# A change to a kernel

A Trainium2 kernel in Tile. Each change is traced through the code before it is run; then its result is given, and at the end why.

## The inputs

From the reference program:

~~~python
D_MODEL = 2048
BATCH = 1
SEQ = 256
DEPTH = 2
N_HEADS = 16
HEAD_DIM = 128
N_KV_HEADS = 4
Q_GROUP = N_HEADS // N_KV_HEADS
ATT_WIDTH = N_HEADS * HEAD_DIM
KV_WIDTH = N_KV_HEADS * HEAD_DIM
MOBA_BLOCK = 256
MOBA_TOPK = 3
Q_CHUNK = 128
SWA_WINDOW = 128
SWA_BLOCK = 128
NUM_BUCKETS = 32
MAX_DISTANCE = 128
D_FF = 5504
CONV_WIDTH = 3
N_A_LAYERS = DEPTH // 2
N_B_LAYERS = DEPTH - N_A_LAYERS
ALPHA = (2.0 * DEPTH) ** 0.25
BETA = (8.0 * DEPTH) ** -0.25
LN_EPS = 1e-5
NEG = -1e30
kernel_name = "yoco_moba_swa_convffn_deepnorm"
_drawn_inputs = setup_inputs
def setup_inputs(seed: int = 0) -> dict:
    key = jax.random.key(seed)
    ks = jax.random.split(key, 16)
    f32 = jnp.float32
    nrm = lambda k, shape, s: jax.random.normal(k, shape, f32) * s
    x = nrm(ks[0], (BATCH, SEQ, D_MODEL), 1.0)
    rel_bias = nrm(ks[1], (NUM_BUCKETS, N_HEADS), 0.5)
    qkv_scale = jnp.concatenate([jnp.ones((2 * ATT_WIDTH,), f32), jnp.full((ATT_WIDTH,), BETA, f32)])
    moba_w_qkv = nrm(ks[2], (N_A_LAYERS, D_MODEL, 3 * ATT_WIDTH), D_MODEL ** -0.5) * qkv_scale
    moba_w_o = nrm(ks[3], (N_A_LAYERS, ATT_WIDTH, D_MODEL), BETA * ATT_WIDTH ** -0.5)
    kv_scale = jnp.concatenate([jnp.ones((KV_WIDTH,), f32), jnp.full((KV_WIDTH,), BETA, f32)])
    swa_w_kv = nrm(ks[4], (D_MODEL, 2 * KV_WIDTH), D_MODEL ** -0.5) * kv_scale
    swa_w_q = nrm(ks[5], (N_B_LAYERS, D_MODEL, ATT_WIDTH), D_MODEL ** -0.5)
    swa_sinks = nrm(ks[6], (N_B_LAYERS, N_HEADS), 1.0)
    swa_w_o = nrm(ks[7], (N_B_LAYERS, ATT_WIDTH, D_MODEL), BETA * ATT_WIDTH ** -0.5)
    ffn_w_up = nrm(ks[8], (DEPTH, D_MODEL, 2 * D_FF), D_MODEL ** -0.5)
    ffn_conv_w = nrm(ks[9], (DEPTH, CONV_WIDTH, 2 * D_FF), CONV_WIDTH ** -0.5)
    ffn_conv_b = nrm(ks[10], (DEPTH, 2 * D_FF), 0.01)
    ffn_w_down = nrm(ks[11], (DEPTH, D_FF, D_MODEL), BETA * D_FF ** -0.5)
    ln_g = 1.0 + nrm(ks[12], (DEPTH, 2, D_MODEL), 0.02)
    ln_b = nrm(ks[13], (DEPTH, 2, D_MODEL), 0.02)
    return {"x": x, "rel_bias": rel_bias, "moba_w_qkv": moba_w_qkv, "moba_w_o": moba_w_o,
            "swa_w_kv": swa_w_kv, "swa_w_q": swa_w_q, "swa_sinks": swa_sinks, "swa_w_o": swa_w_o,
            "ffn_w_up": ffn_w_up, "ffn_conv_w": ffn_conv_w, "ffn_conv_b": ffn_conv_b,
            "ffn_w_down": ffn_w_down, "ln_g": ln_g, "ln_b": ln_b}
def setup_inputs(seed=0):
    import zlib
    import numpy as np
    out = dict(_drawn_inputs(seed))
    spreads = {}
    factors = {'swa_sinks': 25.728, 'ffn_conv_b': 8.0, 'rel_bias': 2.822, 'swa_w_q': 2.747}
    for name, (base, spread) in spreads.items():
        noise = np.random.default_rng([zlib.crc32(name.encode()), seed]).standard_normal(out[name].shape)
        drawn = base * np.exp(spread * noise) if base else spread * noise
        out[name] = __import__('jax').numpy.asarray(drawn.astype(out[name].dtype))
    for name, factor in factors.items():
        out[name] = (out[name] * factor).astype(out[name].dtype)
    return out
~~~

## The kernel

This version passes the check below. Parts that the changes do not touch are left out, as marked.

~~~python
import math
from contextlib import ExitStack
from itertools import cycle
import numpy as np
import concourse.bass as bass
import concourse.tile as tile
from concourse import mybir
from concourse.masks import make_identity
from concourse._compat import with_exitstack
F32 = mybir.dt.float32
F32R = mybir.dt.float32r
AF = mybir.ActivationFunctionType
ALU = mybir.AluOpType
AX = mybir.AxisListType
P = 128
T = 256
D = 2048
KB = D // P
NH = 16
KVH = 4
GRP = NH // KVH
DFF = 5504
FT = DFF // P
NCH = D // 512
NBUCKET = 32
MAXD = 128
SWA = 128
ALPHA = math.sqrt(2.0)
EPS = 1e-5
NEG = -1e30
SCALE = P ** -0.5
UL = 384
RAW_FIRST = 5
RAW_BUFS = 7
DMA_SCRATCH = 4096
HALF_BUFS = 4
AHEAD = HALF_BUFS - 1
HW = 1024
SHIFT = 8
PAD = 64
LINE = 8
SPARE = 4
WARM = 18
MEASURE = ((36, 38), (4, 3))
ENDING = 4
COLS = 2 * (((0, 4), (4, 8), (8, 12), (12, 16)),)
WINDOW_BLOCKS = 2 * (HALF_BUFS + SPARE)
WINDOW = WINDOW_BLOCKS // 2
OPENING = 4
TURNS = 12
TWO_ORDER = [(k, c) for k in range(12) for c in range(2)] + [(k, c) for c in range(2) for k in range(12, KB)]
QUADS = ((14, 12, 6, 6), (14, 12, 6, 0))
LEAD = ((4, 1), (4, 1))
TRAIL = (11, 4)
WO_LEAD = [(k, c) for c in range(2) for k in range(8, 12)] + [(k, 0) for k in range(12, 14)]
WO_MID = [(14, 0), (15, 0)]
WO_LAST = [(k, 1) for k in range(12, 16)]
S_EARLY = 8
S_DIRECT = 2
S_HELD = 2
SUM_AT = {3: 0, 1: 1, 2: 2, 4: 3}
TWO_QUADS = ((0, 1, 2, 4, 5, 6, 3), (5, 4, 0, 1, 2, 3))
SUMS_AHEAD = (0, 1)
SUMS_AT = {8: 0, 9: 1, 10: 2, 11: 3, 12: 4, 13: 5}
QUAD_LIST = [(l, n, j) for l in range(2) for n in range(4) for j in range(QUADS[l][n] // 2)]
DOWN_QUADS = [[q for q in QUAD_LIST if q[0] == l and q[1] < 2] for l in range(2)]
WO_QUADS = [[(l, 2, j) for j in range(QUADS[l][2] // 2)] for l in range(2)]
def quad_halves(l, n):
    if n >= 2:
        return wo_halves(QUADS[l][n])
    q = QUADS[l][n]
    plain = [(k, c) for c in range(2) for k in range(2 * q, FT)]
    two = lambda *b: ("w", *b, *(plain.pop(0) for _ in range(2 - len(b))))
    order = [two() for _ in range(LEAD[l][n])]
    tight = max(q - (len(plain) - (n * (WINDOW_BLOCKS + 2 * TRAIL[l]) or 6)) // 2, 0)
    for i, j in enumerate(j for j in TWO_QUADS[n] if 2 * j < q):
        for x in range(2):
            a, b = (4 * j + 2 * x, 0), (4 * j + 2 * x + 1, 0)
            sums = [("t", j, 2 * x), ("t", j, 2 * x + 1)]
            if i < tight - (0 if x else q // 2):
                order += [sums[0], two(a, b), sums[1]]
            else:
                order += [sums[0], two(a), sums[1], two(b)]
        order.append(two((4 * j + 1, 1), (4 * j + 3, 1)))
    return order + [two() for _ in range(len(plain) // 2)]
def wo_halves(q):
    halves = lambda bs: [("w", *bs[i:i + 2]) for i in range(0, len(bs), 2)]
    if q == 6:
        order = halves([(2 * p + 1, c) for c in range(2) for p in range(q)] + [(12, 0), (13, 0)])
        for i, j in enumerate((2, 0, 1)):
            t = [("t", j, x) for x in range(4)]
            order += t[:2] + halves([(4 * j, 0), (4 * j + 2, 0)]) + t[2:] + (halves(WO_MID) if i == 0 else [])
# ... lines 93 to 97 left out
    order = halves(WO_LEAD)
    sums, others = [("t", j, i) for j in range(len(q) // 2) for i in range(4)], halves(mid)
    while sums:
        order += [sums.pop(0)] + others[:1]
        others = others[1:]
    return order + others + halves(WO_LAST)
def raw_halves(l, n):
    return [h[1:] for h in quad_halves(l, n) if h[0] == "w"]
@with_exitstack
def trunk(ctx: ExitStack, tc: tile.TileContext, wst, wq, xT_in, x_in, relb, umask, sinks, conv_in, ln_g, ln_b, out):
    nc = tc.nc
    ctx.enter_context(tc.manual_schedule())
    const = ctx.enter_context(tc.tile_pool(name="const", bufs=1))
    stat = ctx.enter_context(tc.tile_pool(name="stat", bufs=4))
    big = ctx.enter_context(tc.tile_pool(name="big", bufs=1))
    wpool = ctx.enter_context(tc.tile_pool(name="wpool", bufs=RAW_BUFS))
    spool = ctx.enter_context(tc.tile_pool(name="spool", bufs=HALF_BUFS))
    psum = ctx.enter_context(tc.tile_pool(name="psum", bufs=4, space=bass.MemoryType.PSUM))
    dram = ctx.enter_context(tc.tile_pool(name="dram", bufs=1, space=bass.MemoryType.DRAM))
    gbp = ctx.enter_context(tc.tile_pool(name="gbp", bufs=1))
    tsum = {q: dram.tile([4, P, HW], F32, name=f"t{i}") for i, q in enumerate(QUAD_LIST)}
    source, used = [], iter(range(wst.shape[0]))
    def next_halves(width, shift=0):
        return [(wst[next(used)], shift) for _ in range(width * D // (P * HW))]
    def next_quads(l, n):
        return [(tsum[l, n, h[1]][h[2]] if h[0] == "t" else wst[next(used)], 0) for h in quad_halves(l, n)]
    for l, width in enumerate((D, KVH * P)):
        if QUADS[l][3]:
            source += next_halves(D // 2) + next_halves(D, SHIFT) + next_quads(l, 3) + next_halves(D, SHIFT)
        else:
            source += next_halves(width) + next_halves((2 * D, KVH * P + D)[l], SHIFT)
        source += next_quads(l, 2) + next_halves(D // 2) if QUADS[l][2] else next_halves(D)
        source += next_halves(2 * DFF, SHIFT) + next_quads(l, 0) + next_quads(l, 1)
    source, shifts = zip(*source)
# ... lines 132 to 135 left out
    def pieces(u):
        return (slice(0, HW // 2), slice(HW // 2, HW)) if u < RAW_FIRST else (slice(0, HW),)
    def load_weights(behind=None):
        u = todo["load"]
        if u < n_halves:
            raws[u] = wpool.tile([P, HW], F32, name="raw")
            for j, c in enumerate(pieces(u)):
                nc.sync.dma_start(raws[u][:, c], source[u][:, c])
                if behind:
                    behind(j)
            todo["load"] += 1
    def home(tile, j):
        return [tile[:, k:k + 2, :].rearrange("p a b -> p (a b)") for k in (4 * j, 4 * j + 2)]
    def high_upto(i, behind=None):
        while todo["high"] <= min(i, n_halves - 1):
# ... lines 151 to 153 left out
            else:
                wh = spool.tile([P, HW], F32R, name="wh")
                wl = spool.tile([P, HW + PAD], F32R, name="wl")[:, shifts[s]:shifts[s] + HW]
# ... lines 157 to 164 left out
    def low_piece(s, c):
        wh, wl = placed[s]
        nc.vector.tensor_tensor(out=wl[:, c], in0=raws[s][:, c], in1=wh[:, c].bitcast(F32), op=ALU.subtract)
    def split_upto(i, behind=None):
        while todo["low"] <= min(i, n_halves - 1):
            s = todo["low"]
            high_upto(s, behind)
            if len(pieces(s)) == 1:
                low_piece(s, slice(0, HW))
            placed.pop(s)
            raws.pop(s)
            load_weights()
            todo["low"] += 1
    slot = {"now": 0}
    before, behind, between_splits, ahead_of_splits = {}, {}, [], {}
    def at(n, f, *a, first=False):
        fs = before.setdefault(slot["now"] + n, [])
        fs.insert(0 if first else len(fs), (f, a))
    def soon(n, f, *a):
        ahead_of_splits.setdefault(slot["now"] + n, []).append((f, a))
    def pe_at(n, f, *a):
        behind.setdefault(slot["now"] + n, []).append((f, a))
    def run(agenda):
        for n in sorted(n for n in agenda if n <= slot["now"]):
            for f, a in agenda.pop(n):
                f(*a)
    def step():
        run(behind)
        slot["now"] += 1
# ... lines 194 to 207 left out
    big.tile([P, LINE], F32, name="gap")
    xT = big.tile([P, KB, 2 * T], F32R, name="xT")
    res = big.tile([P, 2, D], F32, name="res")
    st = big.tile([P, NH, 2 * T], F32R, name="st")
    def load_input():
        xc = res.rearrange("p t (a c) -> p (t a) c", c=T)
        def load_x(k, n=2, queue=nc.sync):
            queue.dma_start(xc[:, k:k + n], xT_in[:, k:k + n, :])
        def split_x(k, n=2):
            ks = slice(k, k + n)
            nc.scalar.activation(xT[:, ks, 0:T], xc[:, ks], AF.Copy)
            nc.vector.tensor_tensor(out=xT[:, ks, T:2 * T], in0=xc[:, ks], in1=xT[:, ks, 0:T].bitcast(F32),
                                    op=ALU.subtract)
# ... lines 221 to 237 left out
    def load_residual(t):
        nc.sync.dma_start(res[:, t, :], x_in[t * P:(t + 1) * P, :])
    for t in range(2):
        at(84 + 6 * t, load_residual, t)
    ident = const.tile([P, P], F32, name="ident")
    make_identity(nc, ident)
    warm = psum.tile([P, 512], F32, name="at")
    for _ in range(WARM):
        nc.tensor.transpose(warm[:, 0:P], ident, ident)
    few = const.tile([P, 56], F32, name="few")
# ... lines 248 to 253 left out
    sk = const.tile([P, NH], F32, name="sk")
    nsk = const.tile([P, NH], F32, name="nsk")
    def load_sinks():
        nc.sync.dma_start(sk, bass.AP(tensor=sinks.tensor, offset=sinks.offset, ap=[[0, P], [1, NH]]))
    at(98, load_sinks)
    def sum_weights(q, i):
        w, t = wq[QUAD_LIST.index(q)], tsum[q]
        def add(o, a):
            nc.gpsimd.dma_start(o, a, accum_op=ALU.add, max_dma_last_dim=8 * HW)
        if i < 4:
            nc.sync.dma_start(t[i], w[(0, 1, 1, 2)[i]])
        elif i < 6:
            add(t[i - 4], w[3])
        else:
            add(t[i - 4], t[(0, 2)[i - 6]])
    def plan_sums(quads, n0, period):
        for j, q in enumerate(quads):
            for i, m in ((0, 0), (1, 2), (4, 4), (2, 5), (5, 6), (3, 8), (6, 9), (7, 13)):
                at(n0 + int(j * period + m), sum_weights, q, i)
    def sums_at_end(q):
        for n, i in enumerate((0, 1, 4, 2, 5, 3, 6, 7)):
            at(1 + n, sum_weights, q, i)
    def load_bias(bias, l, h0, h1):
        (nc.gpsimd if l else nc.sync).dma_start(bias[:, h0:h1, :], relb[:, h0:h1, :])
    def mask_bias(bias, mask, h0, h1):
        b = bias[:, h0:h1, :]
        nc.vector.scalar_tensor_tensor(b, b, 1 / SCALE, mask.to_broadcast([P, h1 - h0, 2 * P]), op0=ALU.mult, op1=ALU.add)
    def cols(w, j):
        return w[:, j * P:(j + 1) * P]
    def ws_unit(acc):
        o = acc[:, 0:T]
        def high(wh, k, j, stop=False):
            nc.tensor.matmul(acc, cols(wh, j), xT[:, k, :], start=(k == 0), stop=stop)
        def low(wl, k, j):
            nc.tensor.matmul(o, cols(wl, j), xT[:, k, 0:T], start=False, stop=False)
# ... lines 289 to 303 left out
        def row(n, first):
            o, moving = (acc[:, 0:T], slice(0, T)) if n else (acc, slice(0, 2 * T))
            for k in range(KB):
                nc.tensor.matmul(o, cols(pair[k // 8][n], k % 8), xT[:, k, moving], start=(first and k == 0),
                                 stop=(not first and k == KB - 1), skip_group_check=True)
# ... lines 309 to 319 left out
        def high(u, t, ks):
            part = lambda a: a.rearrange("p (s t c) -> p s t c", s=2, t=2)[:, :, t, :]
            for k in ks:
                nc.tensor.matmul(part(accs[u]), cols(pair[u][k // 8][0], k % 8), part(xT[:, k, :]),
                                 start=(t == 0 and k == 0), stop=False)
# ... lines 325 to 340 left out
        def __init__(self, src, nk):
            self.src, self.nk, self.half, self.pos = src, nk, None, 0
        def block(self, ahead=AHEAD):
            if self.pos % 2 == 0:
                self.half = take(ahead)
            j = self.pos % 2
            self.pos += 1
            return [w[:, j * 512:(j + 1) * 512] for w in self.half]
        def mm(self, acc, k, t, wh, wl, first=0):
            sh = self.src(k)[:, t * P:(t + 1) * P]
            sl = self.src(k)[:, T + t * P:T + (t + 1) * P]
            nc.tensor.matmul(acc, sh, wh, start=(k == first), stop=False)
            nc.tensor.matmul(acc, sh, wl, start=False, stop=False)
            nc.tensor.matmul(acc, sl, wh, start=False, stop=(k == self.nk - 1))
# ... lines 355 to 390 left out
    def acc_tile():
        return psum.tile([P, 512], F32, name="acc")
    def minus(out, a, b):
        nc.vector.tensor_tensor(out=out, in0=a, in1=b, op=ALU.subtract)
    def by_block(a):
        return a.rearrange("p (a b) -> p a b", b=P)
    def four_sums(f, out):
        nc.vector.tensor_tensor(out=by_block(out[:, 0:T]), in0=by_block(f[:, 0, :]), in1=f[:, :, P:T], op=ALU.subtract)
        s = lambda i: out[:, i * P:(i + 1) * P]
        minus(s(2), s(1), f[:, 0, 0:P])
        nc.vector.tensor_tensor(out=s(3), in0=f[:, 1, 0:P], in1=s(2), op=ALU.add)
    def pair_sums(y, f, sm, a, b):
        def whole():
            z = y.bitcast(F32)
            nc.vector.tensor_tensor(out=f, in0=z[:, :, 0:T], in1=z[:, :, T:2 * T], op=ALU.add)
        def combine():
            four_sums(f, sm)
        return whole, combine, lambda: split_four(sm, a, b)
    def split_four(sm, a, b):
        nc.scalar.activation(a, by_block(sm), AF.Copy)
        minus(b, by_block(sm), a.bitcast(F32))
    def scale_shift():
        return [gbp.tile([P, D], F32, name=f"gb{i}") for i in range(2)]
    def two_chunks(l, which, n, src, quad_sums, fold, measure, at_end, scratch, at_half={}):
# ... lines 415 to 441 left out
        def bank(key):
            if key not in banks:
                banks[key] = acc_tile() if isinstance(key, tuple) else psum.tile([P, 512], F32, name="at")
            return banks[key]
        def chain(at_once):
            w = [scratch()[:, i * 512:(i + 1) * 512] for i in range(3)]
            at(0, nc.scalar.activation, w[0], banks["a"], AF.Copy)
            for m, (name, op, i, j, c, t) in enumerate((("s2", ALU.add, 1, 0, 0, 0), ("s3", ALU.add, 2, 1, 0, 1),
                                                        ("s1", ALU.subtract, 1, 1, 1, 0),
                                                        ("s1", ALU.subtract, 2, 2, 1, 1))):
                m, later = (m, 0) if at_once else (2 * m, 1)
                at(m, combine_banks, w[i], banks[name], w[j], op)
                at(m + later, fold, n + c, t, w[0 if name == "s2" else i])
        def evac(n, t, acc):
            fold(n, t, acc)
            if measure:
                measure(n, t)
        def combine_banks(o, a, b, op):
            nc.vector.tensor_tensor(out=o, in0=a, in1=b, op=op)
# ... lines 461 to 490 left out
    def project_out(src, nk, li, homes, preload, turnover=None, paired=None, early_sums=None, wo_sums=None, src_pair=None, direct=None, held=()):
# ... lines 492 to 494 left out
        if paired is not None:
            n_here = sum(len(quad_halves(l, n)) for n in range(2))
        elif QUADS[l][2]:
            n_here = len(quad_halves(l, 2)) + nk
        w0 = nexth["i"] + n_here - WINDOW
        n0 = w0 + WINDOW
        after = homes is not None
        aside.update({w0 + j: (xT, j) for j in range(SPARE)})
        def settle():
            ring, h = homes()
            aside.update({w0 - len(ring) + j: x for j, x in enumerate(ring) if x})
            aside.update({w0 + SPARE + j: h[j] for j in range(4)})
            aside.update({n0 + 4: h[4], n0 + 5: h[5], n0 + 6: h[0], n0 + 7: h[1]})
            first = w0 - len(ring) - AHEAD
            for i in range(first, w0 + 3):
                reach[i] = i + min(AHEAD + (i - first) * 3 // 5, len(ring) - 1)
            for i, s in enumerate((4, 6, 7, 9, 11, 12, 13), w0 - 4):
                reach[i] = min(max(reach[i], w0 + s), n0 + 5)
        stats = stat.tile([P, 2, NCH + 1, 6], F32, name="stats", bufs=1, padded_shape=[P, 2, NCH + 1, 8])
        opened = set()
        def load_gb():
            for i, a in enumerate((ln_g, ln_b)):
                nc.gpsimd.dma_start(gb[i], bass.AP(tensor=a.tensor, offset=a.offset + li * D, ap=[[0, P], [1, D]]))
        def load_gb_piece(n, i):
            a, c = (ln_g, ln_b)[i], slice(n * 512, (n + 1) * 512)
            nc.sync.dma_start(gb[i][:, c], bass.AP(tensor=a.tensor, offset=a.offset + li * D + n * 512,
                                                   ap=[[0, P], [1, 512]]))
        def add(out, a, b):
            nc.vector.tensor_tensor(out=out, in0=a, in1=b, op=ALU.add)
        ag, rs = {}, {}
        if not after:
            ms = stat.tile([P, 6], F32R, name="ms", bufs=1)
            parts = stat.tile([P, 6, 12], F32R, name="parts", bufs=1)
            as_rows = dram.tile([6, (NCH - 1) * 512], F32, name="rows")
            rank, third = [], []
        def fold(n, t, acc):
            z = res[:, t, n * 512:(n + 1) * 512]
            if (n, t) not in opened:
                opened.add((n, t))
                nc.vector.scalar_tensor_tensor(z, z, ALPHA, acc, op0=ALU.mult, op1=ALU.add)
            else:
                add(z, acc, z)
        def measure(n, t):
            nc.vector.bn_stats(stats[:, t, n, :], res[:, t, n * 512:(n + 1) * 512])
        def evac(n, t, acc):
            fold(n, t, acc)
            measure(n, t)
        def sums(p):
            return pair_sums(src_pair(p), paired[:, 0:2 * T].rearrange("p (a b) -> p a b", b=T),
                             paired[:, 2 * T:2 * T + 512], *quad_sums(p))
        def split_sums(p):
            a, b = (xT[:, 2 * p + i:2 * p + 4:2, :] for i in range(2))
            f = early_sums[p // 4][:, p % 4 * 512:(p % 4 + 2) * 512].rearrange("p (a b) -> p a b", b=512)
            nc.scalar.activation(a, f, AF.Copy)
            minus(b, f, a.bitcast(F32))
        def quad_sums(p):
            if wo_sums:
                return wo_sums(p)
            if p < S_EARLY:
                return by_block(xT[:, 2 * p, :]), by_block(xT[:, 2 * p + 1, :])
            if p < first_late:
                return direct(p)
            s, o = late_sums[(p - first_late) // 2], (p - first_late) % 2 * 1024
            return by_block(s[:, o:o + 512]), by_block(s[:, o + 512:o + 1024])
        def both_chunks(n, which, scratch, at_half={}):
            return two_chunks(l, which, n, src, quad_sums, fold, measure, after or not n, scratch, at_half)
        def moments(t):
            ag[t] = next(ring["ag"])
            nc.vector.bn_aggr(ag[t], stats[:, t, 0:NCH if after or not t else NCH + 1, :])
            sd = next(ring["sd"])
            nc.scalar.activation(sd, ag[t][:, 1:2], AF.Sqrt, bias=eps, scale=1.0)
            if t and after:
                nc.scalar.activation(junk, eps, preload)
            rs[t] = next(ring["rs"])
            return sd
        def norm(t, c):
            cs = slice(c[0] * P, c[1] * P)
            z = res[:, t, cs]
            nc.vector.scalar_tensor_tensor(z, z, ag[t][:, 0:1], gb[0][:, cs], op0=ALU.subtract, op1=ALU.mult)
            nc.vector.scalar_tensor_tensor(z, z, rs[t], gb[1][:, cs], op0=ALU.mult, op1=ALU.add)
            if not after:
                nc.sync.dma_start(out[t * P:(t + 1) * P, cs], z)
        def row_parts():
            sg = few[:, 0:24].rearrange("p (i c) -> p i c", i=2)
            for i, a in enumerate((ln_g, ln_b)):
                nc.gpsimd.dma_start(sg[:, i, :], bass.AP(tensor=a.tensor, offset=a.offset + li * D,
                                                         ap=[[12, P], [1, 12]]))
# ... lines 582 to 589 left out
        def rows():
            nc.gpsimd.dma_start(paired[0:6, 0:(NCH - 1) * 512], as_rows)
            for c, w in ((0, 1024), (1024, 512)):
                rank.append(wpool.tile([P, HW], F32R, name="raw")[0:6, 0:w])
                nc.scalar.activation(rank[-1], paired[0:6, c:c + w], AF.Copy)
        def scaled(n):
            z = res[:, 1, n * 512:(n + 1) * 512]
            nc.vector.tensor_tensor(out=z, in0=z, in1=gb[0][:, n * 512:(n + 1) * 512], op=ALU.mult)
        def last_piece(i):
            z = res[:, 1, (NCH - 1) * 512:]
            if i == 0:
                add(z, accs[1], z)
            else:
                add(z[:, 256:], accs[2][:, 0:256], z[:, 256:])
            nc.vector.bn_stats(stats[:, 1, NCH - 1 + i, :], z[:, i * 256:(i + 1) * 256])
        def centre(half):
            z = slice(D - 512 + half * 256, D - 256 + half * 256)
            nc.vector.scalar_tensor_tensor(res[:, 1, z], res[:, 1, z], ag[1][:, 0:1], gb[0][:, z],
                                           op0=ALU.subtract, op1=ALU.mult)
        def split_third():
            z = res[:, 1, 2 * 512:3 * 512]
            hl = wpool.tile([P, HW], F32R, name="raw")
            one = wpool.tile([P, HW], F32R, name="raw")[:, 0:P]
            third.extend((one, hl[:, 0:512], hl[:, 512:]))
            nc.scalar.activation(one, ident, AF.Copy)
            nc.scalar.activation(third[1], z, AF.Copy)
            minus(third[2], z, third[1].bitcast(F32))
        def finish(sd):
            part = lambda n, c=slice(0, 512): res[:, 1, n * 512:(n + 1) * 512][:, c]
            halves_of = (slice(0, 256), slice(256, 512))
            def store(n, c=slice(0, 512)):
                nc.sync.dma_start(out[P:2 * P, n * 512:(n + 1) * 512][:, c], part(n, c))
            def last_chunk(c):
                z = part(NCH - 1, c)
                nc.vector.scalar_tensor_tensor(z, z, rs[1], gb[1][:, D - 512:][:, c], op0=ALU.mult, op1=ALU.add)
                store(NCH - 1, c)
            mean = ag[1][:, 0:1]
            nc.gpsimd.tensor_copy(ms[:, 0:2], mean.to_broadcast([P, 2]))
            nc.gpsimd.tensor_tensor(out=ms[:, 2:3], in0=mean, in1=ms[:, 0:1].bitcast(F32), op=ALU.subtract)
            nc.scalar.activation(ms[:, 3:5], sd.to_broadcast([P, 2]), AF.Copy)
            sums = [psum.tile([P, 512], F32, name="at") for n in range(NCH - 1)]
            for n in range(2):
                nc.tensor.matmul(sums[n], ident, part(n), start=True, stop=False)
            for i in range(2):
                nc.tensor.matmul(sums[2], third[0], third[1 + i], start=(i == 0), stop=False)
            centre(0)
            nc.vector.reciprocal(rs[1], sd)
            minus(ms[:, 5:6], sd, ms[:, 3:4].bitcast(F32))
            pt = psum.tile([P, 512], F32, name="at")
            nc.tensor.transpose(pt[0:6, 0:P], ms.bitcast(F32), ident)
            msT = wpool.tile([P, HW], F32R, name="raw")[0:6, 0:P]
            nc.scalar.activation(msT, pt[0:6, 0:P], AF.Copy)
            for n in range(NCH - 1):
                nc.tensor.matmul(sums[n], msT, rank[n // 2][:, n % 2 * 512:n % 2 * 512 + 512], start=False, stop=True)
            last_chunk(halves_of[0])
            nc.scalar.activation(part(0), sums[0], AF.Copy, scale=rs[1])
            centre(1)
            last_chunk(halves_of[1])
            store(0)
            nc.scalar.activation(part(2), sums[2], AF.Copy, scale=rs[1])
            for c in halves_of:
                nc.vector.tensor_scalar(part(1, c), sums[1][:, c], rs[1], None, op0=ALU.mult)
                store(1, c)
            store(2)
        def turn(t, c):
            k0, k1 = c
            w = (k1 - k0) * P
            pt = psum.tile([P, 512], F32, name="at")
            for k in range(k0, k1):
                nc.tensor.transpose(pt[:, (k - k0) * P:(k - k0 + 1) * P], res[:, t, k * P:(k + 1) * P], ident)
            pt = pt[:, 0:w].rearrange("p (a b) -> p a b", b=P)
            nc.scalar.activation(xT[:, k0:k1, t * P:(t + 1) * P], pt, AF.Copy)
            return pt
        def low(t, c, pt):
            ks = slice(*c)
            nc.vector.tensor_tensor(out=xT[:, ks, T + t * P:T + (t + 1) * P], in0=pt,
                                    in1=xT[:, ks, t * P:(t + 1) * P].bitcast(F32), op=ALU.subtract)
        def late(t, i):
            last = i == WINDOW - 1
            if t == 0 and not after and i == WINDOW // 2:
                for s in range(2):
                    measure(NCH - 2, s)
                for n in range(NCH - 1):
                    scaled(n)
                split_third()
            if t == 0 and last:
                evac(NCH - 1, 0, accs[0])
                sd = moments(0)
# ... lines 678 to 680 left out
                if not after:
                    rows()
            if t == 1 and after:
                first = 3 if paired is None else 4
                if first <= i < first + 4:
                    c = COLS[0][i - first]
                    low(0, c, turn(0, c))
                if 5 <= i < 7:
                    high_upto(n0 + i + 1)
            if t == 1 and last:
                if after:
                    evac(NCH - 1, 1, accs[1])
                else:
                    last_piece(1)
                sd = moments(1)
                if after:
                    nc.vector.reciprocal(rs[1], sd)
                else:
                    finish(sd)
        if paired is not None:
            first_late = S_EARLY + S_DIRECT
            late_sums = [gbp.tile([P, D], F32R, name=f"gb{1 - i}") for i in range((QUADS[l][0] - first_late + 1) // 2)]
            gb = scale_shift()
            both = quad_halves(l, 0) + quad_halves(l, 1)
            last_of = lambda p0, p1=FT: max(i for i, h in enumerate(both) if h[0] == "w" and
                                            any(p0 <= k // 2 < min(p1, QUADS[l][i >= len(quad_halves(l, 0))])
                                                for k, _ in h[1:]))
            quads_end = last_of(0)
            for n in range(NCH):
                if after:
                    at(last_of(0) + 1 + 2 * n, load_gb_piece, n, 1)
                    at(last_of(first_late + 2) + 5 + 4 * n, load_gb_piece, n, 0)
                else:
                    for i in range(2):
                        at(quads_end - 4 + 2 * n + i, load_gb_piece, n, i)
            for i, p in ((1, 0), (2, 4), (3, 6), (6, 2)):
                at(i, split_sums, p)
            for i, sm in enumerate(held):
                at(4 + i, split_four, sm, *quad_sums(first_late + i))
            for p in range(first_late + len(held), QUADS[l][0]):
                for i, f in enumerate(sums(p)):
                    at(S_EARLY + 3 + 6 * (p - first_late - len(held)) + i, f)
            accs = both_chunks(0, 0, lambda: paired)
            for t in range(2):
                at(0, fold, 1, t, accs[t])
                at(MEASURE[l][1] + 3 * t, measure, 1, t)
            if after:
                settle()
            if not after:
                at(40, row_parts)
            accs = both_chunks(2, 1, lambda: paired)
            nc.scalar.activation(junk, eps, AF.Sqrt)
            if not after:
                accs.append(acc_tile())
            else:
                sums_at_end(WO_QUADS[1][0])
            mv.tilewise(accs, nk - WINDOW_BLOCKS, WINDOW_BLOCKS, late, None if after else lambda: last_piece(0))
            return lambda c: norm(1, c), (lambda c: turn(1, c), lambda c, pt: low(1, c, pt))
        gb = scale_shift()
        if QUADS[l][2]:
            quads_end = max(i for i, h in enumerate(quad_halves(l, 2)) if h[0] == "t" or h[1][0] < 2 * QUADS[l][2])
            for i in range(2 * NCH):
                at(quads_end + AHEAD + 1 + i, load_gb_piece, i // 2, i % 2)
            accs = both_chunks(0, 2, lambda: turnover.work.rearrange("p a b -> p (a b)"), {16: (turnover, settle)})
            for t in range(2):
                at(4, evac, 1, t, accs[t])
        else:
            load_gb()
        for n in range(2 if QUADS[l][2] else 0, NCH):
            accs = [acc_tile(), acc_tile()]
            if n == 1 and turnover:
                turnover()
            if n == 1 and after:
                settle()
            if n < NCH - 1:
# ... lines 756 to 758 left out
            else:
                nc.scalar.activation(junk, eps, AF.Sqrt)
                sums_at_end(DOWN_QUADS[l][SUMS_AHEAD[l]])
                mv.chunk(accs, late=late)
        return lambda c: norm(1, c), (lambda c: turn(1, c), lambda c, pt: low(1, c, pt))
    def closing(l, h):
        return h == NH - 1 or (l == 0 and h == NH // 2 - 1)
    def attention(pool, l, h, q, vt, k, bias, oT, pair):
        at_tile = lambda: psum.tile([P, 512], F32, name="at")
# ... lines 768 to 770 left out
        S = {}
        tiles = ((0, slice(0, P)), (1, slice(P, 3 * P)))
        def three(o, a, b, stop=True):
            for i, j in ((0, 0), (1, 0), (0, 1)):
                nc.tensor.matmul(o, a[i], b[j], start=(i == j), stop=(stop and j == 1))
        def scores():
            S["ps"] = ps = at_tile()
            nc.tensor.matmul(ps[:, 0:P], qT[:, 0:P], kT[:, 0:P], start=True, stop=True)
            three(ps[:, P:3 * P], (qs[:, 0, :], qs[:, 1, :]), (ks[:, 0, :], ks[:, 1, :]))
        def logits():
            S["L"] = L = pool.tile([P, 3 * P], F32, name="L", bufs=2)
            for t, c in tiles:
                nc.vector.tensor_tensor_reduce(L[:, c], S["ps"][:, c], bias[:, h, (1 - t) * P:2 * P], -SCALE,
                                               nsk[:, h:h + 1] if l else -NEG, ALU.add, ALU.min, nm[:, t:t + 1])
        def exponentials():
            L = S["L"]
            sm = next(ring["sm"])
            for t, c in tiles:
                nc.scalar.activation(L[:, c], L[:, c], AF.Exp, bias=nm[:, t:t + 1], scale=-1.0, accum_out=sm[:, t:t + 1])
            if l:
                es = next(ring["es"])
# ... lines 792 to 797 left out
        def normalise():
            L = S["L"]
            for t, c in tiles:
                nc.scalar.activation(L[:, c], L[:, c], AF.Copy, scale=rs[:, t:t + 1])
        def transposes():
            S["pt"], L = at_tile(), S["L"]
            pt = S["pt"]
            for j in range(3):
                nc.tensor.transpose(pt[:, j * P:(j + 1) * P], L[:, j * P:(j + 1) * P], ident)
        def probabilities():
            pt = S["pt"]
            if l:
                if h % 2 == 0:
                    pair["p"] = pool.tile([P, 2, 2, 3 * P], F32R, name="PS", bufs=1)
# ... lines 812 to 814 left out
            else:
                S["p"] = o = pool.tile([P, 2, T], F32R, name="PS", bufs=2)
                S["p1"] = p1 = pool.tile([P, P], F32, name="P1", bufs=2)
# ... lines 818 to 820 left out
        def values():
            S["po"] = po = at_tile()
            if l:
                part = lambda c: [pair["p"][:, i, :, c] for i in range(2)]
                three(po.rearrange("p (g c) -> p g c", g=2), vt[0:2], part(slice(0, T)), False)
                for i, j in ((0, 0), (1, 0), (0, 1)):
                    nc.tensor.matmul(po.rearrange("p (g c) -> p g c", g=2)[:, :, P:T], vt[2 + i], part(slice(T, 3 * P))[j],
                                     start=False, stop=(j == 1))
            else:
                three(po[:, 0:T], vt[0:2], [S["p"][:, i, :] for i in range(2)], False)
                nc.tensor.matmul(po[:, P:T], vt[2], S["p1"], start=False, stop=True)
        def outputs():
            po, n = S["po"][:, 0:(1 + l) * T].rearrange("p (g c) -> p g c", g=1 + l), slice(h - l, h + 1)
            nc.scalar.activation(oT[:, n, 0:T], po, AF.Copy)
            minus(oT[:, n, T:2 * T], po, oT[:, n, 0:T].bitcast(F32))
            if l and pair["sums"]:
                pair["sums"](po)
# ... lines 838 to 848 left out
    def layer_attention(l, rest, stage, turnover):
# ... lines 850 to 860 left out
            def early(t, i):
                if t == 0 and i == 5:
                    pts = [turn(c[j]) for j in range(2)]
                    low(c[0], pts[0])
                    norm(c[3])
                    low(c[1], pts[1])
                if t == 0 and i == 7:
                    low(c[2], turn(c[2]))
                if t == 1 and i == 1:
                    low(c[3], turn(c[3]))
                if t == 1 and i < HALF_BUFS:
                    split_upto(n0 + 8 + i)
# ... lines 873 to 875 left out
        bias = pool.tile([P, NH, 2 * P], F32, name="bias", bufs=1)
        mask = pool.tile([P, D], F32, name="xs", bufs=1)[:, None, 0:2 * P]
        at(2, (nc.sync, nc.gpsimd)[l].dma_start, mask[:, 0, :], umask[l])
        plan_sums([(l, 3, j) for j in (2, 0, 1) if 2 * j < QUADS[l][3]], 8, 13)
# ... lines 880 to 888 left out
        def v_group(accs=None):
            if not accs:
                accs = [acc_tile(), acc_tile()]
                Moving(lambda k: xT[:, k, :], KB).chunk(accs)
            return v_evac(accs)
# ... lines 894 to 908 left out
        def v_tiles():
            names = (("vh0", F32R), ("vl0", F32R)) + ((("vh1", F32R), ("vl1", F32R)) if l else (("v1", F32),))
            return [pool.tile([P, 512], dt, name=name, bufs=1 if l else 2) for name, dt in names]
        def v_evac(accs):
            vt = v_tiles()
            def evac():
                for t in range(2):
                    nc.scalar.activation(vt[2 * t], accs[t], AF.Copy)
                    if l or t == 0:
                        minus(vt[2 * t + 1], accs[t], vt[2 * t].bitcast(F32))
            at(0, evac)
            return vt
        def v_quads():
            opened, vts = set(), [v_tiles() for c in range(2)]
            def put(c, t, a):
                vh, vl, v1 = vts[c - 2]
                o = v1 if t else res[:, 1, (c - 2) * 512:(c - 1) * 512]
                if (c, t) not in opened:
                    opened.add((c, t))
                    nc.scalar.activation(o, a, AF.Copy)
                    return
                nc.vector.tensor_tensor(out=o, in0=a, in1=o, op=ALU.add)
                if t == 0:
                    at(c - 1, split_v, vh, vl, o)
            def split_v(vh, vl, o):
                nc.scalar.activation(vh, o, AF.Copy)
                minus(vl, o, vh.bitcast(F32))
# ... lines 936 to 941 left out
        def sum_scratch():
            w = pool.tile([P, 1024], F32, name="fs", bufs=1)
            return w[:, 0:512].rearrange("p (a b) -> p a b", b=T), w[:, 512:]
        def sum_values(p):
            if not places:
                places.extend(gbp.tile([P, D], F32R, name=f"gb{i}") for i in range(2))
            if p == 4:
                places.append(pool.tile([P, D], F32R, name="xs", bufs=1))
            f, sm = sum_scratch()
            return pair_sums(xT[:, 2 * p:2 * p + 2, :], f, sm, *value_sums(p))
        def value_sums(p):
            a = places[p // 2][:, p % 2 * 1024:(p % 2 + 1) * 1024]
            return by_block(a[:, 0:512]), by_block(a[:, 512:])
        def wo_sums(p):
            a = homes[p // 2][:, p % 2 * 1024:(p % 2 + 1) * 1024]
            return by_block(a[:, 0:512]), by_block(a[:, 512:])
        def sum_heads(h):
            if h == 8:
                homes.extend(gbp.tile([P, D], F32R, name=f"gb{i}") for i in range(2))
            if h == 12:
                homes.append(pool.tile([P, D], F32R, name="xs", bufs=1))
            p = SUMS_AT.get(h)
            if p is not None:
                f, sm = sum_scratch()
                for i, step in enumerate(pair_sums(oT[:, 2 * p:2 * p + 2, :], f, sm, *wo_sums(p))):
                    at(6 + i, step)
        def sum_outputs(p):
            if p >= QUADS[l][2]:
                return None
            if p % 2 == 0:
                homes.append(pool.tile([P, D], F32R, name="xs", bufs=1) if p == 4 else
                             gbp.tile([P, D], F32R, name=f"gb{p // 2}"))
            def both_heads(po):
                f, sm = sum_scratch()
                _, combine, split = pair_sums(None, f, sm, *wo_sums(p))
                nc.scalar.activation(f, po, AF.Copy)
                at(1, combine)
                at(2, split)
            return both_heads
        def feat_unit(name, bufs, split, last=False):
            acc = acc_tile()
            ws_unit(acc)
            o = pool.tile([P, T], F32, name=name, bufs=bufs)
            parts = pool.tile([P, 2, split.stop - split.start], F32R, name=name + "s", bufs=bufs)
            def evac():
                nc.scalar.activation(o, acc[:, T:2 * T], AF.Copy)
                nc.vector.tensor_tensor(out=o, in0=acc[:, 0:T], in1=o, op=ALU.add)
                if split.start:
                    nc.vector.tensor_copy(parts[:, 0, :], o[:, split])
                    low()
            def low():
                minus(parts[:, 1, :], o[:, split], parts[:, 0, :].bitcast(F32))
            def high():
                nc.scalar.activation(parts[:, 0, :], o[:, split], AF.Copy)
                low()
# ... lines 997 to 1017 left out
        else:
            vt = v_group(kept)
            ks = [feat_unit("kT", KVH, slice(0, T)) for _ in range(KVH)]
            for h in range(NH):
                q = feat_unit("qT", 2, slice(P, T), h == NH - 1)
                j = h // GRP
                pair = {"sums": sum_outputs(h // 2)} if h % 2 == 0 else pair
                attention(pool, l, h, q, [v[:, j * P:(j + 1) * P] for v in vt], ks[j], bias, oT, pair)
        return project_out(lambda k: oT[:, k, :], NH, 2 * l, turnover.homes, AF.Gelu_apprx_tanh, turnover,
                           wo_sums=wo_sums if QUADS[l][2] else None)
    class FeedForward:
        def __init__(self, l, stage):
            self.l, self.stage = l, stage
        def __call__(self):
            self.pool = pool = self.stage(f"ffn{self.l}")
            self.up = pool.tile([P, FT - NH, 2 * T], F32R, name="up", bufs=1)
            self.cw = pool.tile([P, FT, 2, 4], F32, name="cw", bufs=1)
            self.work = pool.tile([P, 6, T], F32, name="work", bufs=1)
            self.turn = [0, 1, 0]
            nc.gpsimd.dma_start(self.cw, conv_in[self.l])
        def homes(self):
            x, h = ([(tile, j) for j in range(n)] for tile, n in ((xT, SPARE), (self.up, 6)))
            return x + h[:4] + HALF_BUFS * [None] + h[4:], h
        def place(self, n):
            self.turn[n] ^= 1
            return self.work[:, 2 * n + self.turn[n], :]
        def block(self, k):
            return st[:, k, :] if k < NH else self.up[:, k - NH, :]
        def pair(self, p):
            return st[:, 2 * p:2 * p + 2, :] if 2 * p < NH else self.up[:, 2 * p - NH:2 * p - NH + 2, :]
        def direct(self, p):
            d = 4 * (p - S_EARLY)
            b = st[:, 2 * d:2 * d + 8:2, :] if d < NH // 2 else self.up[:, 2 * d - NH:2 * d - NH + 8:2, :]
            return b[:, :, P:2 * P], b[:, :, T + P:2 * T]
        def run(self, rest):
# ... lines 1053 to 1058 left out
            def between(i):
                if i == OPENING - 1:
                    low(cc[0], turn(cc[0]))
                    norm(cc[3])
                if OPENING <= i < OPENING + 3:
                    c = cc[i - OPENING + 1]
                    low(c, turn(c))
                    if i > OPENING:
                        split_upto(n0 + i + 1)
            def conv(i, s, acc, c):
                w = self.cw[:, i, s, :]
                h = self.place(0)
                nc.scalar.activation(h, acc[:, T:2 * T], AF.Copy)
                nc.vector.tensor_tensor(out=h, in0=acc[:, 0:T], in1=h, op=ALU.add)
                nc.vector.tensor_scalar(c, h, w[:, 2:3], w[:, 3:4], op0=ALU.mult, op1=ALU.add)
                nc.vector.scalar_tensor_tensor(c[:, 1:T], h[:, 0:T - 1], w[:, 1:2], c[:, 1:T], op0=ALU.mult, op1=ALU.add)
                nc.vector.scalar_tensor_tensor(c[:, 2:T], h[:, 0:T - 2], w[:, 0:1], c[:, 2:T], op0=ALU.mult, op1=ALU.add)
            def gate(i, g, v):
                nc.vector.tensor_tensor(out=g, in0=g, in1=v, op=ALU.mult)
            def store(i, g):
                b = self.block(i)
                nc.scalar.activation(b[:, 0:T], g, AF.Copy)
                nc.vector.tensor_tensor(out=b[:, T:2 * T], in0=g, in1=b[:, 0:T].bitcast(F32), op=ALU.subtract)
            cs, early, held = {}, [], []
            def sums(p):
                if not early:
                    early.extend(scale_shift())
                four_sums(self.work[:, 2:4, :], early[p // 4][:, p % 4 * 512:(p % 4 + 1) * 512])
            def more_sums(p):
                sm = psum.tile([P, 512], F32, name="at")
                four_sums(self.work[:, 2:4, :], sm)
                if p < S_EARLY + S_DIRECT:
                    at(1, split_four, sm, *self.direct(p))
                else:
                    held.append(sm)
            def after(u, acc):
                i, s = divmod(u, 2)
                cs[s] = self.place(1 + s)
                at(0, conv, i, s, acc, cs[s])
                if s == 0:
                    at(1, nc.scalar.activation, cs[0], cs[0], AF.Gelu_apprx_tanh)
                else:
                    at(0, gate, i, cs[0], cs[1])
                    at(1, store, i, cs[0])
                    if i % 2 and i < 2 * S_EARLY:
                        at(1, sums, i // 2)
                    elif i % 2 and i < 2 * (S_EARLY + S_DIRECT + S_HELD):
                        at(1, more_sums, i // 2)
            mine = DOWN_QUADS[l][SUMS_AHEAD[l] + 1:]
            plan_sums(mine, 0, (4 * FT - 18) / (len(mine) + 1.5))
            accs = [acc_tile() for _ in range(OPENING)]
            def opened(u):
                after(u, accs[u])
                if u < 2:
                    split_upto(n0 + 2 * OPENING + 2 * u + 1)
            ws_opening(accs, between, opened)
            for u in range(OPENING, 2 * FT):
                acc = acc_tile()
                if u < TURNS:
                    ws_unit(acc)
                else:
                    ws_turns(acc, u % 2 == 1)
                after(u, acc)
            homes = None
            if l == 0:
                x, h = ([(tile, j) for j in range(n)] for tile, n in ((xT, SPARE), (st, 4)))
                homes = lambda: (x + HALF_BUFS * [None], h + [(self.up, j) for j in range(2)])
            return project_out(self.block, FT, 2 * l + 1, homes, AF.Exp,
                               paired=self.work.rearrange("p a b -> p (a b)"), early_sums=early, src_pair=self.pair,
                               direct=self.direct, held=held)
    with ExitStack() as held:
        def stage(name):
            held.close()
            return held.enter_context(tc.tile_pool(name=name, bufs=2))
        rest = None
# ... lines 1134 to 1136 left out
def _bucket(d):
    n = np.maximum(d, 0)
    me = NBUCKET // 2
    nf = np.maximum(n, 1).astype(np.float32)
    large = me + (np.log(nf / np.float32(me)) / np.float32(math.log(MAXD / me)) * np.float32(NBUCKET - me)).astype(np.int32)
    return np.where(n < me, n, np.minimum(large, NBUCKET - 1))
def _distance():
    return P + np.arange(P)[:, None] - np.arange(2 * P)
def _masks():
    d = _distance()
    return np.stack([np.where(m, 0.0, NEG) for m in (d >= 0, (d >= 0) & (d < SWA))]).astype(np.float32)
def _by_distance(rel_bias):
    return rel_bias[_bucket(_distance())].transpose(0, 2, 1)
def _still(w):
    k, n = w.shape
    return w.reshape(2, k // P // 2, P, n // P, P).transpose(3, 0, 2, 1, 4).reshape(n // P, 2, P, HW)
def _moving(w):
    k, n = w.shape
    b = w.reshape(k // P, P, n // 512, 512).transpose(2, 0, 1, 3).reshape(-1, 2, P, 512)
    return b.transpose(0, 2, 1, 3).reshape(-1, P, HW)
def _moving_two(w):
    b = w.reshape(KB, P, 2, 512)
    return np.stack([b[k, :, c] for k, c in TWO_ORDER]).reshape(-1, 2, P, 512).transpose(0, 2, 1, 3).reshape(-1, P, HW)
def _paired(w, l, n):
    b = w.reshape(-1, P, 2, 512)
    seq = np.stack([b[k, :, c] for h in raw_halves(l, n) for k, c in h])
    return seq.reshape(-1, 2, P, 512).transpose(0, 2, 1, 3).reshape(-1, P, HW)
def _quads(w_down, w_o, w_v):
    def block(l, n, k, c):
        w, c = ((w_down[l], c), (w_down[l], 2 + c), (w_o[l], c), (w_v, 2 + c))[n]
        return w[k * P:(k + 1) * P, c * 512:(c + 1) * 512]
    def half(l, n, j, i, c):
        return np.concatenate([block(l, n, 4 * j + 2 * x + i, c) for x in range(2)], 1)
    return np.stack([np.stack([half(*q, i, c) for i, c in ((0, 0), (1, 1), (1, 0), (0, 1))]) for q in QUAD_LIST])
# ... lines 1171 to 1180 left out
    def ffn(l):
        up = w_up[l]
        parts.append(np.stack([_still(up[:, :DFF]), _still(up[:, DFF:])], 1).reshape(-1, P, HW))
        for n in range(2):
            parts.append(_paired(w_down[l][:, n * 1024:(n + 1) * 1024], l, n))
    def wo(l, w):
        if QUADS[l][2]:
            parts.append(_paired(w[:, 0:1024], l, 2))
            parts.append(_moving(w[:, 1024:]))
        else:
            parts.append(_moving(w))
# ... lines 1192 to 1199 left out
def kernel(**inputs):
# ... lines 1201 to 1221 left out
    for name, v in host.items():
        v = np.ascontiguousarray(v)
        arrays[f"in_{name}_dram"] = v
        ap[name] = nc.dram_tensor(f"in_{name}_dram", v.shape, mybir.dt.from_np(v.dtype), kind="ExternalInput").ap()
    o = nc.dram_tensor("out_0_dram", (T, D), F32, kind="ExternalOutput").ap()
# ... lines 1227 to 1232 left out
~~~

## The check

Each version is built for the chip and then run in the instruction-level simulator with its race detector on. The run must end, and the outputs must be finite and agree with the reference within bounds. A version can fail by a data race, a semaphore race, a deadlock, NaN or inf, wrong values, a read of memory that it has not written, or a refusal by the build. The simulator fills memory that was never written with NaN and refuses most reads of bytes that still belong to an earlier tile. Tile gives a tile its slot at its first write; tiles of one tag take their slots in the order in which the code first writes them, while other ready work may be reordered; a deadlock over slots is found when the kernel is built. The race detector takes semaphore waits and drains, with what follows from them, as order. Queue order serves between TensorE's matmuls and transposes, except in the row-tile case below; on another engine it does not order a compute instruction's write after an earlier compute instruction's read, whatever the distance. It also counts as data races, when nothing orders them, two engines on one PSUM bank and 32-partition quadrant, reads included; two matmuls from different row tiles of one tiling mode into one bank and quadrant; and two Pool instructions in which different Q7 cores both read or both write the same 16 partitions, the cores being counted from each operand's start partition. A wait on an engine's compute instruction covers its earlier compute instructions. Most reads of SBUF or PSUM bytes last written under another tensor's name are refused, padding included.

## Change 1, to the kernel above

~~~diff
--- before.py
+++ after.py
@@ -49,17 +49,17 @@
 OPENING = 4
 TURNS = 12
 TWO_ORDER = [(k, c) for k in range(12) for c in range(2)] + [(k, c) for c in range(2) for k in range(12, KB)]
-QUADS = ((14, 12, 6, 6), (14, 12, 6, 0))
+QUADS = ((16, 12, 6, 6), (16, 12, 6, 0))
 LEAD = ((4, 1), (4, 1))
 TRAIL = (11, 4)
 WO_LEAD = [(k, c) for c in range(2) for k in range(8, 12)] + [(k, 0) for k in range(12, 14)]
 WO_MID = [(14, 0), (15, 0)]
 WO_LAST = [(k, 1) for k in range(12, 16)]
 S_EARLY = 8
-S_DIRECT = 2
+S_DIRECT = 3
 S_HELD = 2
 SUM_AT = {3: 0, 1: 1, 2: 2, 4: 3}
-TWO_QUADS = ((0, 1, 2, 4, 5, 6, 3), (5, 4, 0, 1, 2, 3))
+TWO_QUADS = ((0, 1, 2, 4, 5, 6, 7, 3), (5, 4, 0, 1, 2, 3))
 SUMS_AHEAD = (0, 1)
 SUMS_AT = {8: 0, 9: 1, 10: 2, 11: 3, 12: 4, 13: 5}
 QUAD_LIST = [(l, n, j) for l in range(2) for n in range(4) for j in range(QUADS[l][n] // 2)]
@@ -554,7 +554,10 @@
                 return by_block(xT[:, 2 * p, :]), by_block(xT[:, 2 * p + 1, :])
             if p < first_late:
                 return direct(p)
-            s, o = late_sums[(p - first_late) // 2], (p - first_late) % 2 * 1024
+            i, o = (p - first_late) // 2, (p - first_late) % 2 * 1024
+            if i == len(late_sums):
+                late_sums.append(wpool.tile([P, HW], F32R, name="raw"))
+            s = late_sums[i]
             return by_block(s[:, o:o + 512]), by_block(s[:, o + 512:o + 1024])
         def both_chunks(n, which, scratch, at_half={}):
             return two_chunks(l, which, n, src, quad_sums, fold, measure, after or not n, scratch, at_half)
@@ -699,7 +702,7 @@
                     finish(sd)
         if paired is not None:
             first_late = S_EARLY + S_DIRECT
-            late_sums = [gbp.tile([P, D], F32R, name=f"gb{1 - i}") for i in range((QUADS[l][0] - first_late + 1) // 2)]
+            late_sums = [gbp.tile([P, D], F32R, name=f"gb{1 - i}") for i in range(2)]
             gb = scale_shift()
             both = quad_halves(l, 0) + quad_halves(l, 1)
             last_of = lambda p0, p1=FT: max(i for i, h in enumerate(both) if h[0] == "w" and
@@ -1087,10 +1090,12 @@
             def more_sums(p):
                 sm = psum.tile([P, 512], F32, name="at")
                 four_sums(self.work[:, 2:4, :], sm)
-                if p < S_EARLY + S_DIRECT:
+                if p < S_EARLY + S_DIRECT - 1:
                     at(1, split_four, sm, *self.direct(p))
-                else:
-                    held.append(sm)
+                    return
+                held.append(sm)
+                if p == S_EARLY + S_DIRECT:
+                    at(1, split_four, held.pop(0), *self.direct(p - 1))
             def after(u, acc):
                 i, s = divmod(u, 2)
                 cs[s] = self.place(1 + s)
@@ -1105,7 +1110,7 @@
                     elif i % 2 and i < 2 * (S_EARLY + S_DIRECT + S_HELD):
                         at(1, more_sums, i // 2)
             mine = DOWN_QUADS[l][SUMS_AHEAD[l] + 1:]
-            plan_sums(mine, 0, (4 * FT - 18) / (len(mine) + 1.5))
+            plan_sums(mine, 0, (4 * FT - 6) / (len(mine) + 1.5))
             accs = [acc_tile() for _ in range(OPENING)]
             def opened(u):
                 after(u, accs[u])
~~~

### Trace

1. The diff, hunk by hunk.
 - `QUADS[l][0]` goes from 14 to 16 for both layers. This reaches `QUAD_LIST`, `tsum`, `wq`, the half order and the host packing.
 - `S_DIRECT` goes from 2 to 3, so `first_late` goes from 10 to 11.
 - `TWO_QUADS[0]` gains quad 7.
 - `quad_sums` adds a tile of tag `raw` in `wpool` when the two `gb` tiles are full.
 - `late_sums` starts with a fixed length of 2.
 - `more_sums` holds p = 10 in PSUM tag `at` and splits it one pair later.
 - The numerator of the `plan_sums` period in the feed-forward goes from 4·FT - 18 to 4·FT - 6.

2. Does the half order stay well formed?
 - For q = 16, `plain` holds blocks 32..42 twice, 22 entries. LEAD takes 8 and leaves 14.
 - `tight` = 16 - (14 - 6)//2 = 12. For x = 0 the tight branch holds while i < 4; for x = 1 it always holds.
 - Trips i = 0..3 take 7 entries each. Trips 4..7 take 8 each and use two plain blocks each, 8 in all.
 - Six plain blocks remain and make three halves. The length is 4 + 28 + 32 + 3 = 67, with every "w" half full.
 - `_paired` and `next_quads` both derive from this list, and `_quads` from `QUAD_LIST`, so host and device orders agree. Closed.

3. Are the DRAM sums written before their loads?
 - Layer 0 has 8 + 6 = 14 quads with 13 in `mine`. The period is (172 - 6)/14.5 = 11.4. The last quad starts at 137 and its last piece falls at 150.
 - Layer 1 has 12 in `mine`: period 12.3, start 135, last piece at 148.
 - At two halves per unit, the up projection spans 172 halves. The first "t" half of the down projection is entry 4; with seven raw tiles and AHEAD 3 its load falls near step 166.
 - Quad 0 of layer 0 is summed by `sums_at_end` earlier. Quad 0 of layer 1 is scheduled on no printed line, and its place is not touched by the diff.
 - The GpSimd DMAs and the later reads go through `tsum` tiles, so Tile orders them by semaphore. The Trainium skill's page on DMA says that the completion semaphore is the order a later DMA needs. Closed for the pieces that move.

4. What does `direct(10)` overwrite?
 - d = 4·(10 - 8) = 8, which is not below NH//2 = 8, so it takes `up[:, 0:8:2]`: blocks 16, 18, 20, 22, second token half, both high and low parts. Shape [P, 4, 128] matches `by_block(sm)`.
 - Could `store(22)` come later and overwrite the sums? `split_four` for p = 10 is queued by `more_sums(11)`, after block 23's gate. `store(22)` ran about two units before. Closed.
 - Does any product still need those bytes? Even blocks' second half is the operand that `four_sums` folds away, as `direct(8)` and `direct(9)` already rely on for blocks 0..14. Blocks 16..22 lie below 24, so the second chunk pair (q = 12) also treats them by quads. p = 8..11 take their sums from `self.work`, not from these blocks. Closed as far as the printed lines go; `two_chunks` is partly left out.

5. The held PSUM tiles.
 - p = 8 and 9 split directly. p = 10 appends. p = 11 appends, then pops p = 10. p = 12 appends.
 - At the end `held` = [11, 12], which matches `quad_sums(first_late + i)`.
 - At most two of the four `at` banks are held at once: p = 10 is split a step after p = 11, well before p = 12. `split_four` reads PSUM on ScalarE and VectorE, and Tile keeps same-bank pairs apart. Closed.

6. The late sums.
 - p = 11, 12 go to `late_sums[0]` (`gb1`) at offsets 0 and 1024. p = 13, 14 go to `late_sums[1]` (`gb0`). p = 15 gives i = 2, o = 0, so it appends a [P, 1024] `raw` tile. Slices 0:512 and 512:1024 fit.
 - Early sums in `gb1` are last read at steps 2 and 3; `late_sums[0]` is written at 4 and 5. `gb0` is last read at 6; p = 13 splits at 13. Old tenants leave first.
 - `load_gb_piece` into `gb0` follows `last_of(13)`, which covers quads 6 and 7. In layer 1 it comes near the end of the second chunk pair. Closed.

7. Pair 15's values.
 - `sums(15)` runs at steps 23, 24, 25. It reads `up` blocks 30, 31, which `direct` does not touch. `f` and `sm` fit in `paired`, 1024 of 1536 columns.
 - Quad 7 is the seventh trip: entries 4 + 28 + 16 = 48 onward. The write at 25 precedes its reads, and `i == len(late_sums)` is true only once, so the later call returns the same tile. Closed.

8. The extra `raw` slot.
 - Seven slots serve the stream, and each `split_upto` trip pops one raw tile and loads the next. Assuming that the left-out start fills all seven, at step 25 halves s+1..s+7 are live. The extra tile's first write on ScalarE then needs the release of s+1, whose readers come later in the code.
 - Is this a cycle? The split of s+1 needs its loaded bytes, which come from an earlier DMA, and `wh`/`wl` slots freed by matmuls on earlier halves. Neither depends on p = 15, whose products start over twenty entries later.
 - The check lets other ready work be reordered past a blocked first write, so that split can go ahead and free the slot. Later loads then wait one split more, with six raw tiles in flight; no split waits for them in return.
 - With strict program order on ScalarE and VectorE, the extra write would wait on a `low_piece` queued behind its own `minus`, which is a cycle. `manual_schedule()` is used here, and no printed line says how strict it is. This stays a real risk.

9. Space and legality. No SBUF or PSUM pool grows: the extra tile shares tag `raw` with the same shape size, 4 KiB per partition. Writes are ScalarE and VectorE into SBUF F32R, legal, and TensorE reads them. The tile is fully written by a and b before use, under its own name. Closed.

10. Weighing. The index changes, the direct overwrite and the held list are consistent. The riskiest new access is the first write of the `raw` tile for p = 15 at step 25. It closes on the split of the next half, which is independent of it and may be reordered ahead. A build-time slot deadlock is the main alternative. The forecast is a pass with moderate confidence.

Verdict before the run: it passes the check (chance of passing: 62 in 100).

### Result

The version deadlocked.

~~~text
DeadlockException: Deadlock detected!
Tile raw_8540 (needed by I-8914, InstActivation from kernel.py::410) is waiting for a slot of tag 'raw' (without tag= or offset=, a tile's tag is its name) of pool 'wpool' (bufs=7); all of that tag's slots are held by raw_8834, raw_8848, raw_8860, raw_8872, raw_8884, raw_8897, raw_8912.
If the tiles on a line above must be live at the same time, raise bufs= for their tag or give some of them another tag.
  line 1232, in kernel: with tile.TileContext(nc) as tc:
~~~

## Trying a fix

Step 8 found this cycle. `raw_8540` is pair 15's tile, and `I-8914` is the ScalarE write in `split_four`. `raw_8834` to `raw_8912` are seven stream halves, whose releasing splits follow in code. The patch lets the stream leave one slot free, since the printed pools leave under 4 KiB for an eighth.

~~~diff
--- before.py
+++ after.py
@@ -174,5 +174,6 @@
             placed.pop(s)
             raws.pop(s)
-            load_weights()
+            if not todo.pop("hold", False):
+                load_weights()
             todo["low"] += 1
     slot = {"now": 0}
@@ -558,4 +559,5 @@
             if i == len(late_sums):
                 late_sums.append(wpool.tile([P, HW], F32R, name="raw"))
+                todo["hold"] = True
             s = late_sums[i]
             return by_block(s[:, o:o + 512]), by_block(s[:, o + 512:o + 1024])
@@ -710,4 +712,5 @@
                                                 for k, _ in h[1:]))
             quads_end = last_of(0)
+            at(last_of(first_late + 4) + 5, load_weights)
             for n in range(NCH):
                 if after:
~~~

The next split skips one load, so six halves remain and pair 15's write finds the seventh slot free. The load is made up five steps after the last half of pair 15, the margin that the `gb0` pieces use. Risks are a left-out line that needs seven loaded halves, steps that do not match halves, and a fault in the added quad that the deadlock hid. Space does not grow. Chance of passing: 72 in 100.

The patched version passed the check.

The run confirms that one idle `raw` slot ends the deadlock and that no second fault was hidden; the patched version was not run on a chip. The patch cures the fault for the check and keeps all 16 pairs. `todo["hold"]` is set when `sums(15)` is planned, so the stream keeps one loaded half fewer from the next split on, well before step 25, until the make-up load. The skip and the make-up load were not tested apart, and that the steps match halves is a guess at left-out lines.

## Why change 1 failed

The deciding rules are the first-write slot rule in the check and the limit of `bufs`, together with the written order that `manual_schedule()` keeps on each engine. A stream half frees its slot only after its `low_piece` has read it, and `split_upto` refills that slot at once while halves remain. The next `low_piece` likely stands behind the pair's `minus` in VectorE's order, and that `minus` needs the stalled ScalarE copy; the message names the wait and the holders, not this return edge.

Before the change `late_sums` used only `gb` tiles. `split_third`, `rows` and `finish` also take `raw` tiles, but at the tail, where `if u < n_halves` has likely ended the refills.

On a chip. The build stops while the instructions are being ordered, so no program exists and nothing reaches a chip.

On a chip. The build stops while the instructions are being ordered, so no program exists and nothing reaches a chip.

The trace in hindsight. Step 8 went wrong. It built the cycle correctly and left it as "a real risk", but it leaned on "The check lets other ready work be reordered past a blocked first write". That leave was taken as a promise that the next half's split would pass the stalled write.

Its "no split waits for them in return" assumed the same. `ctx.enter_context(tc.manual_schedule())`, which the step itself named, and the refill after every `raws.pop(s)` made it likely before the run that no slot stays spare and that written order puts the release after the request. Step 10 carried the error into the forecast: it closed the access by letting the split "be reordered ahead".

The counts in steps 2, 5, 6 and 7 (67 entries, two held banks, pair 15 at steps 23 to 25, entry 48) hold on recount, and the patched version passed with them unchanged.

To carry over. When a tile is added under a tag whose slots a refilling stream keeps full, find in written order the read that frees a slot. If it stands after the new tile's first write under `manual_schedule()`, do not count on reordering to save it: let the stream leave a slot free, or give the tile other storage where there is room.
